# A change to a kernel

A Trainium2 kernel in raw Bass. Each change is traced through the code before it is run; then its result is given, and at the end why.

## The inputs

From the reference program:

~~~python
D_MODEL = 1024
BATCH = 1
SEQ = 512
DEPTH = 2
DEC_BATCH = 8
DEC_SEQ = 8
PAST_LEN = 2048
PAGE_SIZE = 128
N_META = 16
A_HEADS = 8
A_HEAD_DIM = 64
A_ROT = A_HEAD_DIM // 4
A_KV = 2 * A_HEAD_DIM
IDX_HEADS = 8
IDX_DIM = 32
IDX_ROT = IDX_DIM // 4
TOPK_MAX = 256
B_HEADS = 8
Q_LORA = 256
KV_LORA = 128
QK_NOPE = 64
QK_ROPE = 32
V_DIM = 64
MIX_WIDTH = A_HEADS * A_HEAD_DIM + B_HEADS * V_DIM
D_FF = 2816
ROPE_THETA = 500000.0
DEEPNORM_ALPHA = (2 * DEPTH) ** 0.25
DEEPNORM_BETA = (8 * DEPTH) ** -0.25
Q_BLOCK = 128
LN_EPS = 1e-5
RMS_EPS = 1e-6
DSA_ROW = A_KV + IDX_DIM
MLA_ROW = KV_LORA + QK_ROPE
SPLIT_SIZES = (A_HEADS * A_HEAD_DIM, A_KV, IDX_HEADS * IDX_DIM, IDX_DIM, IDX_HEADS, Q_LORA, KV_LORA, QK_ROPE)
SPLIT_POINTS = tuple(int(v) for v in np.cumsum(SPLIT_SIZES)[:-1])
N_IN = int(sum(SPLIT_SIZES))
V_COL_START = A_HEADS * A_HEAD_DIM + A_HEAD_DIM
V_COL_END = A_HEADS * A_HEAD_DIM + A_KV
kernel_name = 'hymba_dsa_mla_macaron_deepnorm_step'
~~~

The reference program's inputs, by name, type and shape:

~~~text
x_prompt: float32 [1, 512, 1024]
x_sample: float32 [8, 8, 1024]
cache_dsa: float32 [2, 160, 128, 160]
cache_mla: float32 [2, 160, 128, 160]
page_table: int32 [8, 16]
meta_tokens: float32 [16, 1024]
ln1_g: float32 [2, 1024]
ln1_b: float32 [2, 1024]
ffn1_w_in: float32 [2, 1024, 5632]
ffn1_w_out: float32 [2, 2816, 1024]
w_in: float32 [2, 1024, 1352]
mla_q_norm: float32 [2, 256]
mla_w_uq: float32 [2, 256, 768]
mla_kv_norm: float32 [2, 128]
mla_w_uk: float32 [2, 128, 8, 64]
mla_w_uv: float32 [2, 128, 8, 64]
w_o: float32 [2, 1024, 1024]
ln2_g: float32 [2, 1024]
ln2_b: float32 [2, 1024]
ffn2_w_in: float32 [2, 1024, 5632]
ffn2_w_out: float32 [2, 2816, 1024]
ln3_g: float32 [2, 1024]
ln3_b: float32 [2, 1024]
~~~

## The kernel

This version passes the check below. Parts that the changes do not touch are left out, as marked.

~~~python
import numpy as np
import concourse.bass as bass
from concourse import mybir
from contextlib import ExitStack
F32 = mybir.dt.float32
F32R = mybir.dt.float32r
BF16 = mybir.dt.bfloat16
I32 = mybir.dt.int32
ALU = mybir.AluOpType
ACT = mybir.ActivationFunctionType
AX = mybir.AxisListType.X
P = 128
DEPTH, D, D_FF = 2, 1024, 2816
SEQ, N_META, DEC_B, DEC_T = 512, 16, 8, 8
PROMPT = SEQ + N_META
SAMPLE = DEC_B * DEC_T
PAST, PAGE = 2048, 128
PAGES = PAST // PAGE
# ... lines 19 to 22 left out
ROWS = [P, P, P, P, TOK - 4 * P]
# ... lines 24 to 42 left out
TOPK_S = min(256, (PAST + DEC_T) // 4)
# ... lines 44 to 46 left out
BLK = 1024
NEG = -1.0e30
TAKEN = -3.0e38
# ... lines 50 to 73 left out
class Map:
    def __init__(self, nc, base):
        self.nc, self.top = nc, (base + 63) // 64 * 64
    def region(self, nbytes):
        at = self.top
        self.top += (nbytes + 63) // 64 * 64
        return at
    def put(self, name, shape, dt, at):
        return self.nc.alloc_sbuf_tensor_at(name, shape, dt, offset=at)
# ... lines 83 to 87 left out
    def load(e, n, s, src, shape=None, first=False, round_=None):
        if not first:
            e.wait_ge(S.split_done, n - (RAW - 1))
        dst = T.raw[:, s, 0:(BLK if shape is None else shape[0] * shape[1])]
# ... lines 92 to 135 left out
    def act_split(e, n, first=False):
# ... lines 137 to 290 left out
def ffn_block(nc, T, S, l, w_in, w_out, ln_g, ln_b):
# ... lines 292 to 298 left out
    T.gb_free = lambda S_: (S_.hlo_done, KF)
# ... lines 300 to 302 left out
    with nc.Block() as block:
        @block.sync
        def _(e):
# ... lines 306 to 316 left out
        def _(e):
# ... lines 318 to 335 left out
        def _(e):
# ... lines 337 to 356 left out
        def _(e):
# ... lines 358 to 371 left out
        def _(e):
# ... lines 373 to 398 left out
C_TRI = C_TRI8 + DEC_T
C_SEL = C_TRI + P
C_PAGE = C_SEL + DEC_B // 2 * P
# ... lines 402 to 404 left out
def constants():
# ... lines 406 to 409 left out
    c[:, C_TRI8:C_TRI] = np.where(t <= row % DEC_T, 0.0, NEG)
    c[:, C_TRI:C_SEL] = np.where(np.arange(P)[None, :] <= row, 0.0, NEG)
    for pair in range(DEC_B // 2):
# ... lines 413 to 418 stand in the diff
    return c
INIT_SEMS = ["x_in", "const_in", "casts", "pages_in", "ident_zero", "ident_done", "index_step", "xt_ps", "xth_done", "xtl_done"]
def init_block(nc, T, S, x_prompt, x_sample, meta, consts, page_table):
    nc_loads = 5
    with nc.Block() as block:
        @block.sync
        def _(e):
# ... lines 426 to 435 left out
        def _(e):
            e.memset(T.ident[:, :], 0.0).then_inc(S.ident_zero, 1)
# ... lines 438 to 440 left out
            e.affine_select(out=T.ident[:, :], in_=T.ident[:, :], compare_op=ALU.not_equal, fill=1.0,
                            base=0, pattern=[[-1, P]], channel_multiplier=1).then_inc(S.ident_done, 1)
# ... lines 443 to 448 left out
            e.tensor_copy(T.tri8[:, :], c[:, C_TRI8:C_TRI])
# ... lines 450 to 456 stand in the diff
            e.wait_ge(S.x_in, 16 * nc_loads)
# ... lines 458 to 469 left out
        def _(e):
            for t in range(TILES):
                e.wait_ge(S.xt_ps, t + 1)
                e.activation(T.xth[:, :, t * P:t * P + ROWS[t]], tp(t), ACT.Copy).then_inc(S.xth_done, 1)
        @block.vector
        def _(e):
# ... lines 476 to 497 left out
def make_tensors(nc, ctx):
    T = Tensors()
    M = Map(nc, nc.sbuf_base)
    T.ps = ctx.enter_context(nc.psum_tensor("ps", [P, 8, 512], F32))
    T.x = M.put("x", [P, TILES, D], F32, M.region(TILES * D * 4))
    T.nc = nc
    T.xth_at = M.region(KD * TOK * 4)
    T.xth = M.put("xth", [P, KD, TOK], F32R, T.xth_at)
    T.xtl = M.put("xtl", [P, KD, TOK], F32R, M.region(KD * TOK * 4))
    T.raw_at = M.region(RAW * BLK * 4)
    T.raw = M.put("raw", [P, RAW, BLK], F32, T.raw_at)
    T.hi_at = M.region(SPLIT * BLK * 4)
    T.whi = M.put("whi", [P, SPLIT, BLK], F32R, T.hi_at)
    T.lo_at = M.region(SPLIT * BLK * 4)
    T.wlo = M.put("wlo", [P, SPLIT, BLK], F32R, T.lo_at)
    T.gb_at = M.region(2 * D * 4)
    T.gb = M.put("gb", [P, 2, D], F32, T.gb_at)
    T.silu = M.put("silu", [P, TOK], F32, T.gb_at)
    T.hf = M.put("hf", [P, 2, TOK], F32, T.gb_at + TOK * 4)
    T.small_at = M.region(8192)
    M2 = Map(nc, T.small_at)
    T.ident = M2.put("ident", [P, P], F32, M2.region(P * 4))
    T.eps = M2.put("eps", [P, 2], F32, M2.region(8))
    T.stats = M2.put("stats", [P, 2, 6], F32, M2.region(48))
    T.mv = M2.put("mv", [P, TILES, 2], F32, M2.region(40))
    T.std = M2.put("std", [P, TILES], F32, M2.region(20))
    T.rstd = M2.put("rstd", [P, TILES], F32, M2.region(20))
    T.nb = M2.put("nb", [P, TILES], F32, M2.region(20))
    T.rope = M2.put("rope", [P, TILES, 2 * ROPE_W], F32, M2.region(TILES * 2 * ROPE_W * 4))
    T.qdelta = M2.put("qdelta", [P, DEC_T], F32, M2.region(DEC_T * 4))
# ... lines 528 to 534 stand in the diff
    T.pagef = M2.put("pagef", [P, DEC_B, PAGES], F32, M2.region(DEC_B * PAGES * 4))
    T.rowf = M2.put("rowf", [P, DEC_B], F32, M2.region(DEC_B * 4))
# ... lines 537 to 542 stand in the diff
    T.cin = M.put("cin", [P, C_END], F32, T.arena)
    T.htl = M.put("htl", [P, KF, TOK], F32R, T.arena + KF * TOK * 4)
    T.M = M
# ... lines 546 to 558 left out
def proj_tensors(T):
    A = Map(T.nc, T.arena)
    T.pg = T.M.put("pg", [P, 4, PAGES, ROW], F32, A.top)
    p = lambda name, shape, at=None: T.M.put(name, shape, F32, A.region(int(np.prod(shape[1:])) * 4) if at is None else at)
    T.qlatT = p("qlatT", [P, BH, TOK])
    T.qaT = p("qaT", [P, AH // 2, TOK])
    T.combT = p("combT", [P, 4, TOK])
    T.kT2 = p("kT2", [P, TOK])
    T.kcT = p("kcT", [P, TOK])
    T.ckvT = p("ckvT", [P, TOK])
    r = lambda name, shape, at=None: T.M.put(name, shape, F32R, A.region(int(np.prod(shape[1:])) * 4) if at is None else at)
    T.QL = T.M.put("QL", [P, DEC_B, P], F32, T.gb_at + 4096)
    T.newT_at = A.top
    T.newT = r("newT", [P, 3, SAMPLE])
    T.newcT = p("newcT", [P, SAMPLE])
    T.z_at = A.top
    T.z = p("z", [P, TILES, N_IN])
    T.comb_at = A.top
    T.QI_at = A.top
    T.QI = r("QI", [P, DEC_B, P], A.top)
    T.QP = r("QP", [P, DEC_B, P], A.top + 4096)
    T.QA = r("QA", [P, DEC_B, P], A.top + 8192)
    T.QB = r("QB", [P, DEC_B, P], A.top + 12288)
    T.score_at = A.top + 16384
    T.comb = p("comb", [P, TILES, IH, ID + PE_D])
    T.qn = p("qn", [P, TILES, BH * NOPE])
    T.qpe = p("qpe", [P, TILES, BH, PE_D])
    assert A.top <= T.arena + 2 * KF * TOK * 4, A.top - T.arena
    X = Map(T.nc, T.xth_at)
    T.cqh = T.M.put("cqh", [P, 2, TOK], F32R, X.region(2 * TOK * 4))
    T.cql = T.M.put("cql", [P, 2, TOK], F32R, X.region(2 * TOK * 4))
    T.qnT = T.M.put("qnT", [P, BH // 2, TOK], F32, X.region(BH // 2 * TOK * 4))
    T.wukT = T.M.put("wukT", [P, BH, P], F32, X.region(BH * P * 4))
    T.kcomb = T.M.put("kcomb", [P, TILES, 2, ID + PE_D], F32, X.region(TILES * P * 4))
    T.kdup = T.M.put("kdup", [P, TILES, 2, AD], F32, X.region(TILES * P * 4))
    T.sI = T.M.put("sI", [SAMPLE, IH, P], F32R, X.region(IH * P * 4))
    T.sA = T.M.put("sA", [SAMPLE, AH, P], F32R, T.xth_at)
    T.sB = T.M.put("sB", [SAMPLE, AH, P], F32R, T.xth_at + 4096)
    T.sN = T.M.put("sN", [SAMPLE, 3, P], F32R, T.gb_at + 2048)
    T.tmp_at = X.top
    T.tmp = [T.M.put(f"rope{i}", [P, TILES * 8 * 16], F32, X.region(TILES * 8 * 16 * 4)) for i in range(2)]
    T.sP = T.M.put("sP", [SAMPLE, BH, P], F32R, T.tmp_at)
    assert X.top <= T.xth_at + 2 * KD * TOK * 4
    G = Map(T.nc, T.gb_at)
    T.wuv = T.M.put("wuv", [P, BH, VD], F32, G.region(BH * VD * 4))
    T.wuk = T.M.put("wuk", [P, BH, NOPE], F32, G.region(BH * NOPE * 4))
    T.gains = T.M.put("gains", [P, QL + RL], F32, G.region((QL + RL) * 4))
    T.tmp += [T.M.put("rope2", [P, TILES * 8 * 16], F32, G.region(TILES * 8 * 16 * 4))]
    assert G.top <= T.gb_at + 2 * D * 4
    T.ssq = T.misc[:, 0:10]
# ... lines 609 to 615 stand in the diff
    class Group:
        def __init__(s, src, dst, wait, engine, only=None, scale=1.0):
            s.src, s.dst, s.wait, s.engine, s.only, s.scale = src, dst, wait, engine, only, scale
# ... lines 619 to 640 left out
    for i, (src, dst) in enumerate(((T.sA, T.QA), (T.sB, T.QB), (T.sI, T.QI), (T.sP, T.QP))):
        g2.append(Group(lambda r, h, src=src: src[:, h, :].bitcast(F32), dst, ("stacked", 12), "act" if i % 2 else "dve", "heads"))
# ... lines 643 to 681 left out
    def out(e, gi, who):
# ... lines 683 to 695 left out
        if g.only is None:
            dst, src = g.dst, colsT(b)
        elif g.only == "new":
            dst, src = g.dst[:, :, :].rearrange("p n c -> p (n c)"), colsT(b, 3 * SAMPLE)
        elif g.only == "heads":
            for half in range(2):
                dst = half_cols(g.dst, half)
# ... lines 703 to 707 left out
        else:
            e.wait_ge(S.wuk_zero, 1)
            for par in range(2):
                rows = slice(64 * par, 64 * par + 64)
# ... lines 712 to 727 left out
    with nc.Block() as block:
        @block.sync
        def _(e):
# ... lines 731 to 766 left out
        def _(e):
# ... lines 768 to 811 left out
        def _(e):
# ... lines 813 to 833 left out
            for i, w in enumerate((QL, RL)):
                e.wait_ge(S.sq_done, 5 * i + 5)
                e.activation(T.sstd[:, 5 * i:5 * i + 5], T.ssq[:, 5 * i:5 * i + 5], ACT.Sqrt, scale=1.0 / w,
                             bias=T.eps[:, 1:2]).then_inc(S.rms_std, 1)
# ... lines 838 to 863 left out
        def _(e):
# ... lines 865 to 936 left out
        def _(e):
# ... lines 938 to 998 left out
NK = [P, 2 * P, 3 * P, 4 * P, PROMPT]
# ... lines 1000 to 1013 stand in the diff
    n = len(units)
    first_unit = {g: units.index((*g, 0)) for g in groups}
    last = {first_unit[g] + (7 if g[1] < 4 else 0): g for g in groups}
    at = {g: i for i, g in enumerate(groups)}
# ... lines 1018 to 1020 left out
    assert all(sum(k for u, k in rounds.items() if u[1] == t) == ROUNDS for t in range(4))
    A = Map(T.nc, T.raw_at)
# ... lines 1023 to 1029 left out
    G = Map(T.nc, T.gb_at + BH * VD * 4)
    bias = T.M.put("pbias", [P, PROMPT], BF16, G.region(PROMPT * 2))
# ... lines 1032 to 1034 left out
    wsel = T.M.put("pwsel", [P, TAIL_Q], F32, A.region(TAIL_Q * 4))
    nmx = T.M.put("pnmx", [P, 3], F32, A.region(12))
# ... lines 1037 to 1043 stand in the diff
    lat4 = T.M.put("plat4", [P, P], F32, Q4.region(P * 4))
    comb4 = T.M.put("pcomb4", [P, 64], F32, Q4.region(256))
# ... lines 1046 to 1052 left out
    flat = T.ps[:, :, :].rearrange("p b c -> p (b c)")
# ... lines 1054 to 1120 left out
    with nc.Block() as block:
        @block.sync
        def _(e):
# ... lines 1124 to 1130 left out
        def _(e):
# ... lines 1132 to 1160 left out
        def _(e):
# ... lines 1162 to 1281 left out
        def _(e):
# ... lines 1283 to 1286 left out
            def mix_hi(q, kind, t):
# ... lines 1288 to 1335 left out
        def _(e):
            nround, nlo, nsround = [0], [0], [0]
            def mix_lo(q, kind, t):
# ... lines 1339 to 1343 left out
            def choose(t, k, start, end):
                r, j = QT[t], chosen.index(t)
                ww = work[0:r, 0:GIVEN + NK[t]]
                if start:
                    d = work[0:r, GIVEN + t * P:GIVEN + t * P + r]
                    if t == 4:
                        e.wait_ge(S.s_read, plan[3]["sum4"] + 1)
                    else:
                        e.wait_ge(S.scored, 8 * t)
                    e.tensor_tensor(d, d, T.trib[0:r, 0:r], ALU.add).then_inc(S.round_done, 1)
                    nround[0] += 1
                    e.wait_ge(S.given_set, j + 1)
                    e.wait_ge(S.round_done, nround[0])
                for _ in range(k):
                    e.max(top[0:r, :], ww).then_inc(S.round_max, 1)
                    e.wait_ge(S.round_max, nround[0] - j)
                    e.match_replace(ww, top[0:r, :], ww, TAKEN).then_inc(S.round_done, 1)
                    nround[0] += 1
                    e.wait_ge(S.round_done, nround[0])
                if end:
                    e.tensor_scalar(bias[0:r, 0:NK[t]], work[0:r, GIVEN:GIVEN + NK[t]], 2 / 3 * TAKEN, NEG,
                                    ALU.is_gt, ALU.mult).then_inc(S.biased, 1)
                    e.wait_ge(S.biased, j + 1)
                    d = bias[0:r, t * P:t * P + r]
                    e.tensor_tensor(d, d, T.trib[0:r, 0:r], ALU.add).then_inc(S.bias_done, 1)
# ... lines 1369 to 1378 left out
            for i, p in enumerate(plan):
# ... lines 1380 to 1392 left out
                if p["norm"]:
# ... lines 1394 to 1402 left out
                    if (kind, t) == ("D", 4):
                        e.tensor_tensor(osb[:, 0:2 * w].rearrange("p (h c) -> p h c", h=2),
                                        flat[:, o:o + w].unsqueeze(1).to_broadcast([P, 2, w]),
                                        rinv[:, a, c:c + 1].unsqueeze(2).to_broadcast([P, 2, w]), ALU.mult).then_inc(S.o_done, 1)
                    else:
                        e.tensor_tensor(osb[:, 0:nh * w].rearrange("p (h c) -> p h c", h=nh),
                                        flat[:, o:o + nh * w].rearrange("p (h c) -> p h c", h=nh),
                                        rinv[:, a, c:c + nh].unsqueeze(2).to_broadcast([P, nh, w]), ALU.mult).then_inc(S.o_done, 1)
                if p["uv"]:
                    mix_lo(p["uv"][0], "M", p["uv"][1])
                for q, kind, t, a in p["ot"]:
                    if kind == "D":
# ... lines 1415 to 1422 stand in the diff
    index = INDEX_FILLS if slot < 2 else 0
    a_layer = index + 2 * SAMPLE_FILLS
    before = 0 if stage == 0 else index + (stage - 1) * SAMPLE_FILLS
    e.wait_ge(T.page_in[slot], l * (16 * a_layer) + 16 * (before + fill + 1))
def page_load(e, T, r, dst, cache, slot):
    e.indirect_dma_start(dst.rearrange("p i c -> p (i c)"), None,
                         cache.rearrange("l n (c i) w -> (l n c) (i w)", i=P // CHUNKS),
                         bass.IndirectOffsetOnAxis(ap=T.rows[:, r:r + 1], axis=0)).then_inc(T.page_in[slot], 16)
def index_block(nc, T, S, l, cache_dsa):
    A = Map(T.nc, T.raw_at)
    ks = T.M.put("iks", [P, 2, PAGES, P], F32R, A.region(2 * PAGES * P * 4))
    ip = [T.M.put("ip0", [P, PAGES, ROW], F32, A.region(PAGES * ROW * 4))]
# ... lines 1435 to 1444 stand in the diff
        if q >= 0:
            e.wait_ge(S.out_dve if jobs[q][1] % 2 else S.out_act, q // 2 + 1)
    with nc.Block() as block:
        @block.gpsimd
        def _(e):
            for r in range(DEC_B):
                if r >= 2:
                    e.wait_ge(S.kl_done, r - 1)
                page_load(e, T, r, ip[r % 2][:, :, :], cache_dsa, r % 2)
        @block.tensor
        def _(e):
            def turn(r):
# ... lines 1457 to 1485 stand in the diff
                dots(2 * p)
# ... lines 1487 to 1491 left out
        def outs(e, r, par, copy, sem):
            for g in (par, par + 2):
                q = 4 * r + g
# ... lines 1495 to 1501 stand in the diff
                pages_there(e, T, l, 0, r % 2, r // 2)
                if r >= 2:
                    e.wait_ge(S.turned, 4 * (r - 1))
# ... lines 1505 to 1510 stand in the diff
            outs(e, 1, 0, cp, S.out_act)
            for p in range(DEC_B // 2):
                for r in (2 * p + 2, 2 * p + 3):
                    if r < DEC_B:
                        high(r)
# ... lines 1516 to 1522 stand in the diff
        @block.vector
        def _(e):
            def low(r):
                e.wait_ge(S.kh_done, r + 1)
                e.tensor_tensor(ks[:, r % 2, :, 64:P].rearrange("p i (a c) -> p i a c", a=2),
                                ip[r % 2][:, :, 2 * AD:ROW].unsqueeze(2).to_broadcast([P, PAGES, 2, ID]),
                                ks[:, r % 2, :, 0:64].rearrange("p i (a c) -> p i a c", a=2).bitcast(F32),
                                ALU.subtract).then_inc(S.kl_done, 1)
            e.memset(wall[:, :, :], 0.0).then_inc(S.w_zero, 1)
            e.wait_ge(S.w_zero, 1)
            for r in range(DEC_B):
# ... lines 1534 to 1539 stand in the diff
            outs(e, 1, 1, e.tensor_copy, S.out_dve)
            for p in range(DEC_B // 2):
                for r in (2 * p + 2, 2 * p + 3):
                    if r < DEC_B:
                        low(r)
# ... lines 1545 to 1569 stand in the diff
    n = kind
    C1 = Map(T.nc, T.arena)
    C1.region(4 * PAGES * ROW * 4)
# ... lines 1573 to 1577 left out
    Z = Map(T.nc, T.z_at)
    ks = T.M.put(n + "ks", [P, 2, PAGES, P], F32R, Z.region(2 * PAGES * P * 4))
    Pb = T.M.put(n + "P", [P, SKEYS], F32, Z.region(SKEYS * 4))
    assert Z.top <= T.comb_at
    A = Map(T.nc, T.raw_at)
# ... lines 1583 to 1593 stand in the diff
    scale = 1.0 if M else D_SCALE
    order = []
# ... lines 1596 to 1601 left out
        for ch in [*own(p), *early(p)]:
# ... lines 1603 to 1617 left out
    def gone(e, j):
        q, who, a, d = jobs[j]
        if who == "O":
            e.wait_ge(S.mix_lo, 2 * (j[1] + 1))
        elif "D" in who:
            e.wait_ge(S.out_dve, d)
        else:
            e.wait_ge(S.out_act, a)
# ... lines 1626 to 1631 left out
    with nc.Block() as block:
        @block.sync
        def _(e):
# ... lines 1635 to 1640 stand in the diff
                return d, pg[:, r % 4, :, RL:RL + PE_D].unsqueeze(2).to_broadcast([P, PAGES, 2, PE_D])
            return ks[:, r % 2, :, 64 * part:64 * part + 64], pg[:, r % 4, :, 0:AD]
        def low(e, r):
            e.wait_ge(S.kh_done, r + 1)
            d, s = kview(r, 1)
            e.tensor_tensor(d, s, kview(r, 0)[0].bitcast(F32), ALU.subtract).then_inc(S.kl_done, 1)
        @block.gpsimd
# ... lines 1648 to 1653 stand in the diff
                    for r_ in (r, r + 1):
                        page_load(e, T, r_, pg[:, r_ % 4, :, :], cache, r_ % 4)
# ... lines 1656 to 1661 left out
        def _(e):
# ... lines 1663 to 1678 left out
            def scores(ch):
# ... lines 1680 to 1685 left out
                if M:
                    gone(e, ("c", ch))
                    ops = [(T.QL, cT), (T.QP, kT)]
                else:
                    ops = [(T.QA, kT), (T.QB, kT)]
# ... lines 1691 to 1699 stand in the diff
                    c = slice(r * DEC_T, (r + 1) * DEC_T)
                    if M:
                        ops = [(T.QL, T.newcT[:, c]), (T.QP, T.newT[:, 2, c])]
# ... lines 1703 to 1705 left out
                        mm = e.matmul(out, q[:, r, :], k, start=b0 and i == 0, stop=False)
                    if not b0:
# ... lines 1708 to 1714 stand in the diff
                take(e, j)
# ... lines 1716 to 1724 left out
            def values(p, g):
# ... lines 1726 to 1728 left out
                if p == 0 and g == 4:
                    e.wait_ge(S.newv_in, 16)
# ... lines 1731 to 1739 left out
            def turn_o(p):
                j = ("o", p)
# ... lines 1742 to 1747 stand in the diff
                for ch in range(8 * p, 8 * p + 8):
# ... lines 1749 to 1756 left out
                for g in range(5):
# ... lines 1758 to 1763 stand in the diff
                for h in range(BH):
# ... lines 1765 to 1767 left out
                mm.then_inc(S.uv_ps, 1)
        def dsa_out(p, par):
            rows = slice(64 * par, 64 * par + 64)
            c = S0 + 2 * p * DEC_T
            dst = lambda x: x[rows, 0:4, c:c + 2 * DEC_T].rearrange("p k (b t) -> p k b t", b=2)
            src = bank(("o", p))[rows, 0:P].rearrange("p (b k u t) -> p u k b t", b=2, u=2, k=4)[:, par]
            return dst, src
        def pt_out(e, p, g, me):
# ... lines 1776 to 1788 left out
            rows, w = (P, 512) if g < 4 else (DEC_T, P)
# ... lines 1790 to 1793 left out
        def mix_out(e, p):
            act = e.engine == mybir.EngineType.Activation
            e.wait_ge(S.bank_ps, jobs[("o", p)][0] + 1)
            for par in range(2):
                dst, src = dsa_out(p, par)
# ... lines 1799 to 1804 left out
        def _(e):
# ... lines 1806 to 1824 left out
            for p in range(PAIRS):
# ... lines 1826 to 1840 left out
                if p > 0 and M:
                    j = ("o", p - 1)
                    e.wait_ge(S.bank_ps, jobs[j][0] + 1)
                    e.activation(olS[:, 2 * p - 2:2 * p, :, :].rearrange("p b h t -> p (b h t)"), bank(j)[:, 0:P], ACT.Copy)\
                     .then_inc(S.out_act, 1)
                if p > 0 and not M:
# ... lines 1847 to 1852 stand in the diff
                e.activation(olS[:, DEC_B - 2:DEC_B, :, :].rearrange("p b h t -> p (b h t)"), bank(j)[:, 0:P], ACT.Copy)\
                 .then_inc(S.ol_done, PAIRS)
                e.wait_ge(S.uv_ps, 1)
                e.activation(T.xth[:, 4:8, S0:TAIL], T.ps[:, 0, 0:4 * SAMPLE].rearrange("p (k c) -> p k c", k=4), ACT.Copy)\
                 .then_inc(S.mix_hi, 1)
            else:
# ... lines 1859 to 1873 stand in the diff
                    if (kd, ch) not in jobs:
# ... lines 1875 to 1881 left out
                    e.tensor_copy(kT[:, s, :], bank((kd, ch))).then_inc(S.out_dve, 1)
# ... lines 1883 to 1886 left out
            for p in range(PAIRS):
                for ch in range(8 * p, 8 * p + 8):
                    if ch in own(p):
# ... lines 1890 to 1898 stand in the diff
                if p > 0:
                    e.wait_ge(S.exp_done, 2 * p)
                if M:
                    e.tensor_reduce(st[:, 1:2], st[:, 4:8], AX, ALU.max, negate=True).then_inc(S.nmax_done, 1)
                else:
                    e.tensor_reduce(st[:, 0:1], st[:, 4:8], AX, ALU.max).then_inc(S.max_done, 1)
                    e.wait_ge(S.max_done, p + 1)
# ... lines 1906 to 1915 stand in the diff
                    pt_out(e, p, g, "D")
                e.wait_ge(S.exp_done, 2 * p + 2)
                e.tensor_tensor(st[:, 2:3], st[:, 8:9], st[:, 9:10], ALU.add).then_inc(S.rinv_done, 1)
# ... lines 1919 to 1924 left out
                if M:
                    e.tensor_scalar(osb[:, :], T.ps[:, 5, 0:P], st[:, 3:4], None, ALU.mult).then_inc(S.o_done, 1)
                else:
                    e.tensor_scalar(osb[:, :].rearrange("p (a c) -> p a c", a=2),
# ... lines 1929 to 1935 stand in the diff
            else:
                mix_out(e, PAIRS - 1)
    nc.all_engine_barrier(sems_to_clear=S.range)
def mix_out_block(nc, T, S, l, w_o, ln_g, ln_b):
    load, hi, lo = stream_ops(T, S)
    T.gb_free = lambda S_: None
    sp2, act2, dve2, pool2, pe2 = out_stage(nc, T, S, KD, 0, T.xth, T.xtl, 1.0, lambda e, g, k, t: None)
    with nc.Block() as block:
        @block.sync
        def _(e):
            sp2(e, lambda k: w_o[bass.ds(l, 1), k * P:(k + 1) * P, :].rearrange("l p n -> p (l n)"), ln_g, ln_b, l)
        @block.scalar
        def _(e):
# ... lines 1949 to 1952 left out
        def _(e):
# ... lines 1954 to 1957 left out
        def _(e):
# ... lines 1959 to 1963 left out
        def _(e):
            pe2(e)
    nc.all_engine_barrier(sems_to_clear=S.range)
def build(nc, W, O):
    with ExitStack() as ctx:
        T = make_tensors(nc, ctx)
# ... lines 1970 to 1977 left out
        T.page_in = [page_s.all[n] for n in PAGE_SEMS]
# ... lines 1979 to 1989 left out
        with nc.Block() as block:
            @block.sync
            def _(e):
# ... lines 1993 to 2015 left out
~~~

## The check

Each version is built for the chip and then run in the instruction-level simulator with its race detector on. The run must end, and the outputs must be finite and agree with the reference within bounds. A version can fail by a data race, a semaphore race, a deadlock, NaN or inf, wrong values, a read of memory that it has not written, or a refusal by the build. The simulator fills memory that was never written with NaN and refuses most reads of bytes that still belong to an earlier tile. The race detector takes semaphore waits and drains, with what follows from them, as order. Queue order serves between TensorE's matmuls and transposes, except in the row-tile case below; on another engine it does not order a compute instruction's write after an earlier compute instruction's read, whatever the distance. It also counts as data races, when nothing orders them, two engines on one PSUM bank and 32-partition quadrant, reads included; two matmuls from different row tiles of one tiling mode into one bank and quadrant; and two Pool instructions in which different Q7 cores both read or both write the same 16 partitions, the cores being counted from each operand's start partition. A wait on an engine's compute instruction covers its earlier compute instructions. Most reads of SBUF or PSUM bytes last written under another tensor's name are refused, padding included.

## Change 1, to the kernel above

~~~diff
--- before.py
+++ after.py
@@ -413,6 +413,7 @@
         for m in range(P):
             token = (2 * pair + m // (P // 2)) * DEC_T + m % DEC_T
             c[token, C_SEL + pair * P + m] = 1.0
+            c[SAMPLE + token, C_SEL + pair * P + m] = 1.0
     c[:, C_PAGE:C_CHUNK] = (row // CHUNKS == np.arange(PAGES)[None, :])
     c[:, C_CHUNK:C_Q16] = row % CHUNKS
     c[:, C_Q16:] = (row % 16 == np.arange(16)[None, :])
@@ -450,7 +451,7 @@
             e.tensor_copy(T.q16[:, :], c[:, C_Q16:C_END])
             e.tensor_copy(T.tri8b[:, :], c[:, C_TRI8:C_TRI])
             e.tensor_copy(T.trib[:, :], c[:, C_TRI:C_SEL])
-            e.tensor_copy(T.selb[:, :, :].rearrange("p a c -> p (a c)"), c[0:SAMPLE, C_SEL:C_PAGE]).then_inc(S.casts, 1)
+            e.tensor_copy(T.selb[:, :, :].rearrange("p a c -> p (a c)"), c[:, C_SEL:C_PAGE]).then_inc(S.casts, 1)
         @block.tensor
         def _(e):
             e.wait_ge(S.ident_done, 1)
@@ -528,7 +529,7 @@
     T.tri8 = M2.put("tri8", [P, DEC_T], F32, M2.region(DEC_T * 4))
     T.identb = M2.put("identb", [P, P], BF16, M2.region(P * 2))
     T.trib = M2.put("trib", [P, P], BF16, M2.region(P * 2))
-    T.selb = M2.put("selb", [SAMPLE, DEC_B // 2, P], BF16, M2.region(DEC_B // 2 * P * 2))
+    T.selb = M2.put("selb", [P, DEC_B // 2, P], BF16, M2.region(DEC_B // 2 * P * 2))
     T.tri8b = M2.put("tri8b", [P, DEC_T], BF16, M2.region(DEC_T * 2))
     T.iw = M2.put("iw", [P, TILES, IH], F32, M2.region(TILES * IH * 4))
     T.pages = M2.put("pages", [P, DEC_B, PAGES], I32, M2.region(DEC_B * PAGES * 4))
@@ -537,6 +538,7 @@
     T.rows = M2.put("rows", [P, DEC_B], mybir.dt.uint32, M2.region(DEC_B * 4))
     T.q16 = M2.put("q16", [P, 16], F32, M2.region(64))
     T.misc = M2.put("misc", [P, 256], F32, M2.region(1024))
+    T.slist = M2.put("slist", [P, TOPK_S], F32, M2.region(TOPK_S * 4))
     assert M2.top <= T.small_at + 8192
     T.arena = M.region(2 * KF * TOK * 4)
     T.hth = M.put("hth", [P, KF, TOK], F32R, T.arena)
@@ -609,7 +611,6 @@
     T.sstd = T.misc[:, 10:20]
     T.srstd = T.misc[:, 20:30]
     T.wcol = T.misc[:, 32:40]
-    T.stop = T.misc[0:SAMPLE, 48:56]
 def proj_block(nc, T, S, l, W, O):
     load, hi, lo = stream_ops(T, S)
     NZ = 12
@@ -1000,14 +1001,17 @@
 STEP_UNITS = [("D", 0), ("D", 1), ("D", 2), ("D", 3)]
 STEPS_HERE = 8 * len(STEP_UNITS)
 STEPS_THERE = 2 * TOPK_S // 8 - STEPS_HERE
-def sample_step(e, T, S, j):
+def sample_step(e, T, S, j, first=0):
+    k = j // 2
+    best = T.slist[:, 8 * k:8 * k + 8]
+    left = T.score if k == 0 else T.swork
     if j % 2 == 0:
-        if j > 0:
-            e.wait_ge(S.s_round_done, j // 2)
-        e.max(T.stop[:, :], T.score[:, :]).then_inc(S.s_round_max, 1)
+        if j > first:
+            e.wait_ge(S.s_round_done, k - first // 2)
+        e.max(best, left[:, :]).then_inc(S.s_round_max, 1)
     else:
-        e.wait_ge(S.s_round_max, j // 2 + 1)
-        e.match_replace(T.score[:, :], T.stop[:, :], T.score[:, :], TAKEN).then_inc(S.s_round_done, 1)
+        e.wait_ge(S.s_round_max, k - first // 2 + 1)
+        e.match_replace(T.swork[:, :], best, left[:, :], TAKEN).then_inc(S.s_round_done, 1)
 def prompt_block(nc, T, S):
     groups = [("M", 0), ("M", 4), ("D", 4), ("D", 0)] + [(kind, t) for t in (1, 2, 3) for kind in "MD"]
     units = [(kind, t, h) for kind, t in groups for h in range(8 if t < 4 else 1)]
@@ -1037,7 +1041,8 @@
     top = T.M.put("ptop", [P, 8], F32, A.region(32))
     rsum = T.M.put("prsum", [P, 2, 9], F32, A.region(72))
     rinv = T.M.put("prinv", [P, 2, 9], F32, A.region(72))
-    tail = T.score_at + (SKEYS * 4 + 63) // 64 * 64
+    tail = T.score_at + 2 * HKEYS * 4
+    assert tail % 64 == 0
     pads = [T.M.put(f"pkeys{i}", [P, PROMPT], F32, at_) for i, at_ in
             enumerate((tail, tail + PROMPT * 4, T.QI_at, A.region(PROMPT * 4)))]
     Q4 = Map(T.nc, tail + 2 * PROMPT * 4)
@@ -1415,8 +1420,10 @@
                         mix_lo(q, kind, t)
     nc.all_engine_barrier(sems_to_clear=S.range)
 SKEYS = PAST + DEC_T
-INDEX_SEMS = ["w_zero", "w_set", "kh_done", "kl_done", "turned",
-              "out_act", "out_dve", "dots_done", "relu_done", "weighed", "scored", "newv_in"]
+HPAST = PAST // 2
+HKEYS = HPAST + DEC_T
+INDEX_SEMS = ["w_zero", "w_set", "kh_done", "kl_done", "turned", "out_act", "out_dve", "dots_done", "relu_done", "weighed",
+              "new_dots", "new_relu", "new_weighed", "scored"]
 PAGE_SEMS = ["page_in0", "page_in1", "page_in2", "page_in3"]
 INDEX_FILLS, SAMPLE_FILLS = DEC_B // 2, DEC_B // 4
 def pages_there(e, T, l, stage, slot, fill):
@@ -1435,10 +1442,12 @@
     wall = T.M.put("wall", [P, DEC_B // 2, SAMPLE], F32, A.region(DEC_B // 2 * SAMPLE * 4))
     X = Map(T.nc, T.xth_at)
     kT = T.M.put("ikT", [P, 2, PAST], F32R, X.region(2 * PAST * 4))
-    R = T.M.put("irelu", [P, SKEYS], F32, X.region(SKEYS * 4))
+    R = T.M.put("irelu", [P, PAST], F32, X.region(PAST * 4))
     ip.append(T.M.put("ip1", [P, PAGES, ROW], F32, X.region(PAGES * ROW * 4)))
     assert A.top <= T.gb_at - 4096 and X.top <= T.xth_at + 2 * KD * TOK * 4
-    T.score = T.M.put("score", [SAMPLE, SKEYS], F32, T.score_at)
+    new_relu = T.M.put("inew", [P, DEC_B // 2, DEC_T], F32, X.region(DEC_B // 2 * DEC_T * 4))
+    T.score = T.M.put("score", [P, HKEYS], F32, T.score_at)
+    T.swork = T.M.put("swork", [P, HKEYS], F32, T.score_at + HKEYS * 4)
     flat = T.ps[:, :, :].rearrange("p b c -> p (b c)")
     jobs = [(r, g) for r in range(DEC_B) for g in range(4)]
     def freed(e, q):
@@ -1457,29 +1466,36 @@
                 e.wait_ge(S.kl_done, r + 1)
                 for g in range(4):
                     q = 4 * r + g
-                    freed(e, q - 3)
+                    freed(e, q - 2)
                     for k in range(4):
-                        mm = e.transpose(T.ps[:, 5 + q % 3, k * P:(k + 1) * P], ks[:, r % 2, 4 * g + k, :].bitcast(F32),
+                        mm = e.transpose(T.ps[:, 6 + q % 2, k * P:(k + 1) * P], ks[:, r % 2, 4 * g + k, :].bitcast(F32),
                                          T.ident[:, :])
                     mm.then_inc(S.turned, 1)
             def dots(r):
-                if r % 2 == 0 and r > 0:
-                    e.wait_ge(S.scored, r)
                 e.wait_ge(S.out_act, 2 * r + 2)
                 e.wait_ge(S.out_dve, 2 * r + 2)
-                for c in range(5):
-                    out = T.ps[:, c, :] if c < 4 else T.ps[:, 4, 0:DEC_T]
-                    rhs = kT[:, r % 2, c * 512:(c + 1) * 512] if c < 4 else T.newT[:, 1, r * DEC_T:(r + 1) * DEC_T]
-                    mm = e.matmul(out, T.QI[:, r, :], rhs, start=r % 2 == 0, stop=r % 2 == 1)
+                for c in range(4):
+                    mm = e.matmul(T.ps[:, c, :], T.QI[:, r, :], kT[:, r % 2, c * 512:(c + 1) * 512],
+                                  start=r % 2 == 0, stop=r % 2 == 1)
                 mm.then_inc(S.dots_done, 1)
             def weigh(p):
                 e.wait_ge(S.relu_done, p + 1)
                 if p == 0:
-                    e.wait_ge(S.w_set, DEC_B)
-                for c in range(5):
-                    w = 512 if c < 4 else DEC_T
-                    mm = e.matmul(T.ps[0:SAMPLE, c, 0:w], wall[:, p, :], R[:, c * 512:c * 512 + w], start=True, stop=True)
+                    e.wait_ge(S.scored, 1)
+                for b in range(2):
+                    for u in range(2):
+                        rhs = R[:, 1024 * b:1024 * b + 1024].rearrange("q (i u p) -> q u i p", u=2, p=64)[:, u]
+                        mm = e.matmul(T.ps[64 * u:64 * u + 64, 4 + b, :], wall[:, p, :], rhs, start=p == 0, stop=p == DEC_B // 2 - 1)
                 mm.then_inc(S.weighed, 1)
+            for r in range(DEC_B):
+                mm = e.matmul(T.ps[:, 0, r // 2 * DEC_T:(r // 2 + 1) * DEC_T], T.QI[:, r, :], T.newT[:, 1, r * DEC_T:(r + 1) * DEC_T],
+                              start=r % 2 == 0, stop=r % 2 == 1)
+            mm.then_inc(S.new_dots, 1)
+            e.wait_ge(S.w_set, DEC_B)
+            e.wait_ge(S.new_relu, 1)
+            for p in range(DEC_B // 2):
+                mm = e.matmul(T.ps[64:P, 4, 0:DEC_T], wall[:, p, :], new_relu[:, p, :], start=p == 0, stop=p == DEC_B // 2 - 1)
+            mm.then_inc(S.new_weighed, 1)
             turn(0)
             turn(1)
             for p in range(DEC_B // 2):
@@ -1495,7 +1511,7 @@
                 e.wait_ge(S.turned, q + 1)
                 if r >= 2:
                     e.wait_ge(S.dots_done, r - 1)
-                copy(kT[:, r % 2, g * 512:(g + 1) * 512], T.ps[:, 5 + q % 3, :]).then_inc(sem, 1)
+                copy(kT[:, r % 2, g * 512:(g + 1) * 512], T.ps[:, 6 + q % 2, :]).then_inc(sem, 1)
         @block.scalar
         def _(e):
             def high(r):
@@ -1505,6 +1521,8 @@
                 e.activation(ks[:, r % 2, :, 0:64].rearrange("p i (a c) -> p i a c", a=2),
                              ip[r % 2][:, :, 2 * AD:ROW].unsqueeze(2).to_broadcast([P, PAGES, 2, ID]), ACT.Copy).then_inc(S.kh_done, 1)
             cp = lambda d, s: e.activation(d, s, ACT.Copy)
+            e.wait_ge(S.new_dots, 1)
+            e.activation(new_relu[:, :, :].rearrange("q p c -> q (p c)"), T.ps[:, 0, 0:DEC_B // 2 * DEC_T], ACT.Relu).then_inc(S.new_relu, 1)
             high(0)
             high(1)
             outs(e, 0, 0, cp, S.out_act)
@@ -1516,7 +1534,7 @@
                 e.wait_ge(S.dots_done, 2 * p + 2)
                 if p > 0:
                     e.wait_ge(S.weighed, p)
-                e.activation(R[:, :], flat[:, 0:SKEYS], ACT.Relu).then_inc(S.relu_done, 1)
+                e.activation(R[:, :], flat[:, 0:PAST], ACT.Relu).then_inc(S.relu_done, 1)
                 for r in (2 * p + 2, 2 * p + 3):
                     if r < DEC_B:
                         outs(e, r, 0, cp, S.out_act)
@@ -1534,6 +1552,9 @@
                 h = slice(64 * (r % 2), 64 * (r % 2) + 64)
                 e.tensor_scalar(wall[h, r // 2, r * DEC_T:(r + 1) * DEC_T], T.qdelta[h, :], T.wcol[h, r:r + 1], None,
                                 ALU.mult).then_inc(S.w_set, 1)
+            e.wait_ge(S.new_weighed, 1)
+            e.memset(T.score[0:64, HPAST:HKEYS], TAKEN)
+            e.tensor_tensor(T.score[64:P, HPAST:HKEYS], T.ps[64:P, 4, 0:DEC_T], T.tri8[64:P, :], ALU.add).then_inc(S.scored, 1)
             low(0)
             low(1)
             outs(e, 0, 1, e.tensor_copy, S.out_dve)
@@ -1545,25 +1566,14 @@
                 for r in (2 * p + 2, 2 * p + 3):
                     if r < DEC_B:
                         outs(e, r, 1, e.tensor_copy, S.out_dve)
-                e.wait_ge(S.weighed, p + 1)
-                for new in range(2):
-                    dst, src = T.score[:, PAST:SKEYS], flat[0:SAMPLE, PAST:SKEYS]
-                    if not new:
-                        dst = T.score[:, 0:PAST].rearrange("t (p i) -> t i p", i=PAGES)
-                        src = flat[0:SAMPLE, 0:PAST].rearrange("t (i p) -> t i p", i=PAGES)
-                    if p == 0:
-                        e.tensor_copy(dst, src).then_inc(S.scored, 1)
-                    else:
-                        e.wait_ge(S.scored, 2 * p)
-                        e.tensor_tensor(dst, dst, src, ALU.add).then_inc(S.scored, 1)
-            e.wait_ge(S.scored, DEC_B)
-            new = T.score[:, PAST:SKEYS]
-            e.tensor_tensor(new, new, T.tri8[0:SAMPLE, :], ALU.add)
+            e.wait_ge(S.weighed, DEC_B // 2)
+            e.tensor_copy(T.score[:, 0:HPAST].rearrange("t (p i) -> t i p", i=PAGES),
+                          flat[:, 4 * 512:4 * 512 + HPAST].rearrange("t (i p) -> t i p", i=PAGES))
     nc.all_engine_barrier(sems_to_clear=S.range)
-STEP_CHUNKS = [0, 1, 2, 4, 5, 6]
 SAMPLE_SEMS = ["s_round_max", "s_round_done", "newv_in", "kh_done", "kl_done", "bank_ps", "out_act", "out_dve",
                "chunk_used", "part_done", "s_done", "max_done", "nmax_done", "exp_done", "pv_done", "rinv_done", "o_done", "o_ps", "ol_done",
-               "uv_ps", "mix_hi", "mix_lo", "bias_set"]
+               "uv_ps", "mix_hi", "mix_lo", "half_out", "ones_set", "swapped", "choice", "same_ps", "same_out", "rank_ps", "bias_set"]
+CHOICE = 11
 def sample_block(nc, T, S, l, kind, cache, new_rows, next_cache=None):
     M = kind == "M"
     VW, VAT = (RL, 0) if M else (AD, AD)
@@ -1583,11 +1593,18 @@
     kT = T.M.put(n + "kT", [P, 3, 512], F32R, A.region(3 * 2048))
     if M:
         cT = T.M.put(n + "cT", [P, 3, 512], F32, A.region(3 * 2048))
-    else:
-        bias = T.M.put("sbias", [SAMPLE, SKEYS], BF16, A.region(SKEYS * 2))
+    L = Map(T.nc, T.raw_at + 20480)
+    bias = T.M.put(n + "bias", [P, HKEYS], BF16, L.region(HKEYS * 2))
+    if M:
+        swap = T.M.put("swap", [P, TOPK_S], F32, L.region(TOPK_S * 4))
+        sameT = T.M.put("sameT", [P, HPAST // P + 1, P], BF16, L.region((HPAST // P + 1) * P * 2))
+        upto = T.M.put("upto", [P, 5 * P], BF16, L.region(5 * P * 2))
+        big = T.M.put("big", [P, TOPK_S], F32, L.region(TOPK_S * 4))
+        cut = T.M.put("cut", [P, 8], F32, L.region(32))
+    assert L.top <= T.gb_at - 4096
     PT = T.M.put(n + "PT", [P, 2, 512], F32, A.region(4096))
     newv = T.M.put(n + "newv", [DEC_T, DEC_B, VW], F32, A.region(DEC_B * VW * 4))
-    assert A.top <= T.gb_at - 4096
+    assert A.top <= T.raw_at + 20480
     flat = T.ps[:, :, :].rearrange("p b c -> p (b c)")
     stage = 1 if M else 2
     PAIRS = DEC_B // 2
@@ -1635,6 +1652,10 @@
             c0 = 0 if M else AD
             e.dma_start(newv[:, :, :], new_rows[bass.ds(l, 1), :, :, c0:c0 + VW].rearrange("l b t c -> t (l b) c"))\
              .then_inc(S.newv_in, 16)
+            if M:
+                e.wait_ge(S.s_round_max, TOPK_S // 8 - STEPS_HERE // 2)
+                for to, of in ((slice(0, 64), slice(64, P)), (slice(64, P), slice(0, 64))):
+                    e.dma_start(swap[to, :], T.slist[of, :]).then_inc(S.half_out, 16)
         def kview(r, part):
             if M:
                 d = ks[:, r % 2, :, 64 * part:64 * part + 64].rearrange("p i (a c) -> p i a c", a=2)
@@ -1648,6 +1669,11 @@
         def _(e):
             for r in range(0 if M else 2, 4):
                 page_load(e, T, r, pg[:, r, :, :], cache, r)
+            if M:
+                e.memset(upto[:, :], 1.0).then_inc(S.ones_set, 1)
+                e.wait_ge(S.ones_set, 1)
+                e.affine_select(out=upto[:, 0:P], in_=upto[:, 0:P], compare_op=ALU.is_ge, fill=0.0,
+                                base=0, pattern=[[1, P]], channel_multiplier=-1).then_inc(S.ones_set, 1)
             for r in range(DEC_B):
                 if r >= 4 and r % 2 == 0:
                     e.wait_ge(S.pv_done, r // 2 - 1)
@@ -1691,9 +1717,10 @@
                 for i, (q, k) in enumerate(ops):
                     mm = e.matmul(out, q[:, r, :], k[:, s, :], start=b0 and i == 0, stop=not b0 and i == len(ops) - 1 and M)
                 if not M and not b0:
-                    if ch == 4:
-                        e.wait_ge(S.bias_set, 3)
-                    mm = e.matmul(out, T.selb[:, r // 2, :], bias[:, g * 512:(g + 1) * 512], start=False, stop=True)
+                    for u in range(2):
+                        rows = slice(64 * u, 64 * u + 64)
+                        mm = e.matmul(out.rearrange("q (i u p) -> q u i p", u=2, p=64)[:, u], T.selb[rows, r // 2, :],
+                                      bias[rows, 256 * g:256 * g + 256], start=False, stop=u == 1)
                 mm.then_inc(S.chunk_used, 1)
                 if g == 3:
                     out = T.ps[:, 4, 0:DEC_T]
@@ -1708,7 +1735,7 @@
                         if M:
                             mm = e.matmul(out, T.identb[:, :], T.tri8b[:, :], start=False, stop=True)
                         else:
-                            mm = e.matmul(out, T.selb[:, r // 2, :], bias[:, PAST:SKEYS], start=False, stop=True)
+                            mm = e.matmul(out, T.selb[64:P, r // 2, :], bias[64:P, HPAST:HKEYS], start=False, stop=True)
                         mm.then_inc(S.s_done, 1)
             def turn_p(p, g):
                 j = ("p", p, g)
@@ -1742,6 +1769,24 @@
                 take(e, j)
                 e.wait_ge(S.o_done, p + 1)
                 e.transpose(bank(j)[:, 0:P], osb[:, :], T.ident[:, :]).then_inc(S.bank_ps, 1)
+            def turn_same():
+                e.wait_ge(S.choice, CHOICE)
+                for c in range(HPAST // P):
+                    e.transpose(T.ps[:, c // 4, (c % 4) * P:(c % 4 + 1) * P], T.swork[:, c * P:(c + 1) * P], T.ident[:, :])
+                e.transpose(T.ps[0:DEC_T, 2, 0:P], T.swork[:, HPAST:HKEYS], T.ident[:, :]).then_inc(S.same_ps, 1)
+            def rank_same():
+                e.wait_ge(S.ones_set, 2)
+                e.wait_ge(S.same_out, 2)
+                n = HPAST // P
+                for c in range(n):
+                    for b in range(c // 4, 2):
+                        at = (c % 4) * P if b == c // 4 else 0
+                        rhs = upto[:, 0:512 - at] if b == c // 4 else upto[:, P:P + 512]
+                        e.matmul(T.ps[:, 3 + b, at:512], sameT[:, c, :], rhs, start=c == 0, stop=c % 4 == 3 and b == c // 4)
+                for c in range(n):
+                    e.matmul(T.ps[:, 2, 0:DEC_T], sameT[:, c, :], upto[:, P:P + DEC_T], start=c == 0, stop=False)
+                e.matmul(T.ps[:, 2, 0:DEC_T], sameT[0:DEC_T, n, :], upto[0:DEC_T, 0:DEC_T], start=False, stop=True)\
+                 .then_inc(S.rank_ps, 1)
             for p in range(PAIRS):
                 if p == 0:
                     turn_chunk(0)
@@ -1758,6 +1803,10 @@
                     if g < 4:
                         turn_p(p, g + 1)
                     values(p, g)
+                    if M and p == PAIRS - 1 and g == 1:
+                        turn_same()
+            if M:
+                rank_same()
             turn_o(PAIRS - 1)
             if M:
                 e.wait_ge(S.ol_done, PAIRS)
@@ -1847,6 +1896,11 @@
                     mix_out(e, p - 1)
                 for g in range(5):
                     pt_out(e, p, g, "A")
+                    if M and p == PAIRS - 1 and g == 2:
+                        e.wait_ge(S.same_ps, 1)
+                        e.activation(sameT[:, 0:HPAST // P, :].rearrange("p c q -> p (c q)"), flat[:, 0:HPAST], ACT.Copy)\
+                         .then_inc(S.same_out, 1)
+                        e.activation(sameT[0:DEC_T, HPAST // P, :], T.ps[0:DEC_T, 2, 0:P], ACT.Copy).then_inc(S.same_out, 1)
             if M:
                 j = ("o", PAIRS - 1)
                 e.wait_ge(S.bank_ps, jobs[j][0] + 1)
@@ -1859,15 +1913,50 @@
                 mix_out(e, PAIRS - 1)
         @block.vector
         def _(e):
-            nround = [0]
-            if not M:
-                e.tensor_scalar(bias[:, 0:PAST].rearrange("t (i p) -> t i p", i=PAGES),
-                                T.score[:, 0:PAST].rearrange("t (p i) -> t i p", i=PAGES),
-                                2 / 3 * TAKEN, NEG, ALU.is_gt, ALU.mult).then_inc(S.bias_set, 1)
-                e.tensor_scalar(bias[:, PAST:SKEYS], T.score[:, PAST:SKEYS], 2 / 3 * TAKEN, NEG, ALU.is_gt, ALU.mult)\
+            done = [STEPS_HERE]
+            def steps(count):
+                for _ in range(count):
+                    if done[0] < 2 * TOPK_S // 8 - 1:
+                        sample_step(e, T, S, done[0], STEPS_HERE)
+                        done[0] += 1
+            mine, theirs, thr, left = T.slist[:, :], swap[:, :] if M else None, None, None
+            if M:
+                thr, left = cut[:, 0:1], cut[:, 1:2]
+            def last_chosen():
+                assert done[0] == 2 * TOPK_S // 8 - 1
+                e.wait_ge(S.half_out, 32)
+                e.tensor_tensor(big[:, :], mine, swap[:, ::-1], ALU.max).then_inc(S.choice, 1)
+                e.wait_ge(S.choice, 1)
+                e.tensor_reduce(thr, big[:, :], AX, ALU.min).then_inc(S.choice, 1)
+                e.wait_ge(S.choice, 2)
+                e.tensor_scalar(T.swork[:, :], T.score[:, :], thr, None, ALU.is_equal).then_inc(S.choice, 1)
+                e.tensor_scalar(big[:, :], mine, thr, None, ALU.is_gt).then_inc(S.choice, 1)
+                e.wait_ge(S.choice, 4)
+                e.tensor_reduce(cut[:, 2:3], big[:, :], AX, ALU.add).then_inc(S.choice, 1)
+                e.wait_ge(S.choice, 5)
+                e.tensor_scalar(big[0:64, :], theirs[0:64, :], thr[0:64, :], None, ALU.is_gt).then_inc(S.choice, 1)
+                e.tensor_scalar(big[64:P, :], theirs[64:P, :], thr[64:P, :], None, ALU.is_ge).then_inc(S.choice, 1)
+                e.wait_ge(S.choice, 7)
+                e.tensor_reduce(cut[:, 3:4], big[:, :], AX, ALU.add).then_inc(S.choice, 1)
+                e.wait_ge(S.choice, 8)
+                e.tensor_tensor(cut[:, 2:3], cut[:, 2:3], cut[:, 3:4], ALU.add).then_inc(S.choice, 1)
+                e.wait_ge(S.choice, 9)
+                e.tensor_scalar(left, cut[:, 2:3], -1.0, float(TOPK_S), ALU.mult, ALU.add).then_inc(S.choice, 1)
+                e.tensor_scalar(T.score[:, :], T.score[:, :], thr, NEG, ALU.is_le, ALU.mult).then_inc(S.choice, 1)
+            def choose():
+                e.wait_ge(S.rank_ps, 1)
+                e.wait_ge(S.choice, CHOICE)
+                for c, rank in ((slice(0, HPAST), flat[:, 3 * 512:3 * 512 + HPAST]), (slice(HPAST, HKEYS), T.ps[:, 2, 0:DEC_T])):
+                    e.scalar_tensor_tensor(T.swork[:, c], rank, left, T.swork[:, c], ALU.is_le, ALU.mult).then_inc(S.bias_set, 1)
+                e.wait_ge(S.bias_set, 2)
+                inner = lambda x: x[:, 0:HPAST].rearrange("t (p i) -> t p i", i=PAGES)
+                e.scalar_tensor_tensor(bias[:, 0:HPAST].rearrange("t (i p) -> t p i", i=PAGES), inner(T.swork), -NEG, inner(T.score),
+                                       ALU.mult, ALU.add).then_inc(S.bias_set, 1)
+                new = slice(HPAST, HKEYS)
+                e.scalar_tensor_tensor(bias[:, new], T.swork[:, new], -NEG, T.score[:, new], ALU.mult, ALU.add)\
                  .then_inc(S.bias_set, 1)
-                e.wait_ge(S.bias_set, 2)
-                e.tensor_tensor(bias[:, PAST:SKEYS], bias[:, PAST:SKEYS], T.tri8b[0:SAMPLE, :], ALU.add).then_inc(S.bias_set, 1)
+                e.wait_ge(S.bias_set, 4)
+                e.tensor_tensor(bias[:, new], bias[:, new], T.tri8b[:, :], ALU.add).then_inc(S.bias_set, 1)
             def chunk_out(ch):
                 s = ch % 3
                 for kd in ("c", "k"):
@@ -1890,9 +1979,10 @@
                         chunk_out(ch)
                     if ch >= 8 * p + 6:
                         part_max(p, ch - 8 * p - 6)
-                    if M and ch % 8 in STEP_CHUNKS:
-                        sample_step(e, T, S, nround[0])
-                        nround[0] += 1
+                    if M and p < PAIRS - 1:
+                        steps(1)
+                    if M and p == PAIRS - 1 and ch % 8 == 3:
+                        last_chosen()
                 part_max(p, 2)
                 part_max(p, 3)
                 e.wait_ge(S.part_done, 4 * p + 4)
@@ -1906,10 +1996,8 @@
                     e.tensor_scalar(st[:, 1:2], st[:, 0:1], -scale, None, ALU.mult).then_inc(S.nmax_done, 1)
                 for ch in early(p):
                     chunk_out(ch)
-                if M:
-                    for _ in range(STEPS_THERE // PAIRS - len(STEP_CHUNKS)):
-                        sample_step(e, T, S, nround[0])
-                        nround[0] += 1
+                if M and p < PAIRS - 1:
+                    steps(3)
                 if p > 0 and not M:
                     mix_out(e, p - 1)
                 for g in range(5):
@@ -1929,7 +2017,7 @@
                                     T.ps[:, 5, 0:AD].unsqueeze(1).to_broadcast([P, 2, AD]), st[:, 3:4], None,
                                     ALU.mult).then_inc(S.o_done, 1)
             if M:
-                assert nround[0] == STEPS_THERE
+                choose()
                 e.wait_ge(S.mix_hi, 1)
                 e.tensor_tensor(T.xtl[:, 4:8, S0:TAIL], T.ps[:, 0, 0:4 * SAMPLE].rearrange("p (k c) -> p k c", k=4),
                                 T.xth[:, 4:8, S0:TAIL].bitcast(F32), ALU.subtract).then_inc(S.mix_lo, 1)
~~~

### Trace

1. Hunks in order.
- `constants`: a second one at row `SAMPLE + token` of the selector columns.
- `init_block`: `T.selb` is cast from all 128 rows.
- `make_tensors`: `selb` grows to 128 partitions, and `slist` [P, 256] F32 is added to the small area.
- `proj_tensors`: `T.stop` goes.
- `sample_step`: writes `slist` and `swork`, and takes `first`.
- `prompt_block`: `tail` is rewritten.
- Constants and semaphores: `HPAST` = 1024, `HKEYS` = 1032, new `INDEX_SEMS`.
- `index_block`: `score` and `swork` are [P, 1032]; turn banks become 6 and 7; new keys go first through banks 0 and 4; weighing accumulates in banks 4 and 5; one final copy.
- `sample_block`: an `L` area holds `n + "bias"` and, for M, `swap`, `sameT`, `upto`, `big`, `cut`; new DMAs, Pool mask, ranking matmuls, `last_chosen`, `choose`; the bias matmuls split by `u`; the old D bias code is removed.

2. Space in the small area. ident 512, six 64-byte slots 384, qdelta and tri8 128, identb and trib 512, selb 1024, tri8b 64, iw 192, pages and pagef 1024, rowf, rows and q16 192, misc 1024, slist 1024: 6080 without `rope`. `ROPE_W` is left out. With 28 (8+4+16), rope takes 1152 and the total is 7232 of 8192. This fits unless the width is over 52.

3. `tail`. 2·1032·4 = 8256 = 129·64, and the old value was 8224 rounded up to 8256. The pads do not move, and `swork` at +4128 ends at `tail`. Closed.

4. Sample area. For M, kT 6144 + cT 6144 + PT 4096 + newv 4096 = 20480, exactly the asserted bound. `L` takes 2112+1024+2304+1280+1024+64 = 7808, ending at 28288. The index block already fits 16384+10240+1024 = 27648 below `gb_at - 4096`. That span is a multiple of 4096, since raw, hi and lo are each whole multiples, so it is at least 28672. Fits. `inew` comes after its assert: 16384+8192+10240+128 = 34944, against 2·8·592·4 = 37888. Fits.

5. Index block, new keys. Each even `r` starts and each odd `r` closes its own 8 columns of bank 0, so a later `start` that clears the bank's bits harms no open group. ACT waits `new_dots`, and PE waits `new_relu` before weighing into bank 4, rows 64 to 127. DVE reads that after `new_weighed`, then increments `scored`; `weigh(0)` waits `scored` 1 before rewriting bank 4. No collision. Does the early DVE wait on `new_weighed` deadlock? Its chain is `new_dots`, ACT, `w_set`, all issued before any `low`. It closes.

6. Index block, past keys. `turn` with `freed(e, q - 2)`: for q=2 it waits for the copy of q=0, same parity, same bank 6; the last, q=31, waits on q=29. `weigh` sends u=0 to partitions 0-63 and u=1 to 64-127 of banks 4 and 5; the contraction is all 128 rows, so these are column tiles. `start` clears only the written quadrants, as the Trainium skill's PSUM page has it. The final copy waits `weighed` 4 and gives key order (p i) per half. Closed.

7. `sample_step`. In the prompt block j runs 0..31 with k 0..15. In block M j=32 has k=16 and no wait, j=33 waits `s_round_max` 1, j=34 waits `s_round_done` 1, and j=62 (k=31) waits 15. `steps` gives 8+3 for each of three pairs, 33, capped at 31, so `done` = 63. Max increments number 16, and the sync wait is 32−16 = 16. No hang. The two DMAs use one semaphore and the full 32 is awaited.

8. `last_chosen`. Increments: max 1, reduce 2, equality and greater 4, sum 5, two halves 7, sum 8, add 9, `left` and score 11 = `CHOICE`. Every reuse of `big` follows a wait past its reader. `max(mine, swap reversed)` yields the 256 largest of two descending lists, and its minimum is the threshold. Lower ties are taken first, because the upper half counts `theirs` with `is_ge`. Values agree. `-NEG + NEG` is 0, so a chosen tie gets bias 0.

9. Ranking. `upto` is written by Pool, with `ones_set` 1 between memset and select and 2 awaited by PE. Bank 3 gets c=0..3, bank 4 gets c=0..7, bank 2 the new keys. Each bank's first matmul has `start`; the K=8 tail into bank 2 has row start 0. DVE reads after `rank_ps`. The ACT reads of banks 0-2 precede through `same_out` 2. Who frees banks 0 to 4 earlier rests partly on omitted lines in `turn_p` and `exp`; nothing printed contradicts it.

10. Block D now uses `bias[rows, 256 * g:256 * g + 256]`. Who writes it? The name is `T.M.put(n + "bias", ...)` with `n = kind`, and `M = kind == "M"`. Block M and the other kind therefore make two tensors with different names on the same bytes, `raw_at + 20480`. The only writers are the `scalar_tensor_tensor` and `tensor_tensor` in `choose()`, called under `if M:`. The two `tensor_scalar` writes and the add that stood under `if not M:` are removed. So block D's first odd-r chunk makes PE read its own `bias`, whose bytes were last written under M's name.

11. Does another write stand between? D's `A` map ends at or below `raw_at + 20480`, and nothing printed in D writes the `L` bytes. Were some omitted line to refill them, it would have to be the moved selection, whose values exist only in M's `choose`. The check refuses most reads of bytes last written under another tensor's name. The barrier orders the two blocks but does not rename the bytes. This is met at the u=0 matmul, on every schedule.

12. Next, the same loop: `T.selb[rows, r // 2, :]` with rows 0-63 and then 64-127, both [64,128] stationary, both into one bank and all quadrants at alternating columns. Contraction 64 from partitions 0 and 64 gives different row tiles of one tiling mode, with no wait between them. The PSUM page of the Trainium skill reports that such writes to one bank and quadrant collide, with software left to order them. A second fault, a data race, which needs u=1 to follow u=0.

13. The new-key matmul with `T.selb[64:P]` into bank 4 has only one 64-row tile there; its neighbours there have K=128. No further fault.

14. Ranking. Both faults are certain. The stale-name read occurs at u=0, one instruction before the row-tile pair can collide. The forecast is a refused read of D's `bias`, with a PSUM race as the second candidate.

Verdict before the run: it reads memory that it has not written, or goes out of bounds (chance of passing: 4 in 100).

### Result

The version read memory that it had not written, or went out of bounds.

~~~text
RuntimeError: Attempt to read data for sbuf tensor Dbias_7784 (id: 127) accessed memory that's potentially conflicting with
  - Mbias_6390 (line 82, 
~~~

## Trying a fix

Step 10 found this fault: `Dbias_7784` (id 127) is the reading name, `Mbias_6390` the one holding the bytes; the message is cut after "line 82". A repair must let both blocks share M's tensor. Step 12's row-tile pair needs a wait, so it is mended too.

~~~diff
--- before.py
+++ after.py
@@ -1595,5 +1595,7 @@
         cT = T.M.put(n + "cT", [P, 3, 512], F32, A.region(3 * 2048))
     L = Map(T.nc, T.raw_at + 20480)
-    bias = T.M.put(n + "bias", [P, HKEYS], BF16, L.region(HKEYS * 2))
+    if M:
+        T.sbias = T.M.put("sbias", [P, HKEYS], BF16, L.region(HKEYS * 2))
+    bias = T.sbias
     if M:
         swap = T.M.put("swap", [P, TOPK_S], F32, L.region(TOPK_S * 4))
@@ -1722,4 +1724,7 @@
                         mm = e.matmul(out.rearrange("q (i u p) -> q u i p", u=2, p=64)[:, u], T.selb[rows, r // 2, :],
                                       bias[rows, 256 * g:256 * g + 256], start=False, stop=u == 1)
+                        if u == 0:
+                            mm.then_inc(S.bias_set, 1)
+                            e.wait_ge(S.bias_set, 4 * (r // 2) + g + 1)
                 mm.then_inc(S.chunk_used, 1)
                 if g == 3:
~~~

Block D now reads the tensor that `choose` wrote, at the same address, so no space total grows. `bias_set` is otherwise idle in D; one increment per odd-r chunk makes its count `4 * (r // 2) + g + 1`, provided the chunks run in ascending order. The wait orders the two row tiles. The main risk is a hidden race or wrong value, since D's scores have not yet run; passing is likelier than not. Chance of passing: 77 in 100.

The patched version passed the check.

The pass confirms the shared name; what the added wait closes was not tested alone, and the patch was not run on a chip. Sharing the tensor moves no bytes and changes no access, so for the reported fault the patch only quiets the check. The wait keeps the two halves from overlapping, which the rule on row tiles forbids them in one bank and quadrant. "A repair must let both blocks share" is too strong: D could refill its own from `T.score` and `T.swork`. "D's scores have not yet run" is false: even-r chunks came first. The count's `r`, `g` and `b0` rest on left-out lines.

## Why change 1 failed

The check decides by its own rule: most reads of bytes last written under another tensor's name are refused, the matmul's read of D's `bias` among them. In the passing kernel, block D filled its own `sbias` before reading it. A chip would, as far as the printed lines show, read what `choose()` wrote; there only the row-tile pair would likely collide, by the Trainium skill's PSUM page, and the wait orders it.

The trace in hindsight. The forecast was right, and step 10 decided it; step 11 rightly found no printed line that refills the bytes. Its claim that the values exist only in `choose()` is too strong: `choose()` builds the bias from `T.swork` and `T.score`, which block D could read too, as far as the printed lines show. Recounted: 8256 in step 3; 20480, 7808 and 34944 in step 4; 31 remaining steps and 16 maxima in step 7; `CHOICE` 11 in step 8. Step 2 guessed the rope width, step 9 left the freeing of banks 0 to 4 to omitted lines, and step 13 assumed K=128 neighbours whose D operands are partly left out. Step 14 calls both faults certain, but the runs show only the first: the failing run stopped before step 12's pair was complete, and the patched version keeps that pair with a wait between its halves.

To carry over. When a change moves the writes of a buffer from one block to another, check that the remaining reader uses the very tensor that was written, because each block's own `put`, here under `n + "bias"`, makes a second tensor over the same bytes. The check allows such an overlap, but refuses most reads of bytes last written under another tensor's name.
